# Order of the three-term split-precision matmuls inside the shared `gemm` helper

A Trainium2 kernel in Tile, reviewed for correctness before it was run.

## The reference

~~~python
import math, functools
import jax, jax.numpy as jnp
from jax import lax
import numpy as np
D_MODEL = 1024
BATCH = 1
SEQ = 1024
DEPTH = 1
DEC_BATCH = 8
DEC_SEQ = 4
PAST_LEN = 4096
PAGE_SIZE = 128
ATTN_WIDTH = D_MODEL // 2
HEAD_DIM = 64
N_HEADS = ATTN_WIDTH // HEAD_DIM
N_KV_HEADS = 2
GROUP = N_HEADS // N_KV_HEADS
KV_WIDTH = N_KV_HEADS * HEAD_DIM
WINDOW = 128
POOL_WIDTH = D_MODEL - ATTN_WIDTH
POOL_WINDOWS = (2, 4, 8, 16)
N_POOL_GROUPS = len(POOL_WINDOWS)
POOL_GROUP_WIDTH = POOL_WIDTH // N_POOL_GROUPS
POOL_STATE = max(POOL_WINDOWS) - 1
IN_WIDTH = ATTN_WIDTH + 2 * KV_WIDTH + POOL_WIDTH
MIX_WIDTH = ATTN_WIDTH + POOL_WIDTH
D_FF = ((8 * D_MODEL + 3 * 256 - 1) // (3 * 256)) * 256
PLE_DIM = 256
EPS = 1e-6
kernel_name = "hymba_pool_swa_sink_decoder_step"
def _rms(x, g):
    xf = x.astype(jnp.float32)
    y = xf * lax.rsqrt(jnp.mean(xf * xf, axis=-1, keepdims=True) + EPS)
    return (y * g.astype(jnp.float32)).astype(x.dtype)
def _sink_attention(q, k, v, mask, sinks):
    s = jnp.einsum('bnqhgd,bnkhd->bnhgqk', q, k).astype(jnp.float32) * (HEAD_DIM ** -0.5)
    s = jnp.where(mask[None, :, None, None], s, -jnp.inf)
    sink = sinks.astype(jnp.float32)[None, None, :, :, None, None]
    m = jnp.maximum(jnp.max(s, axis=-1, keepdims=True), sink)
    p = jnp.exp(s - m)
    denom = jnp.sum(p, axis=-1, keepdims=True) + jnp.exp(sink - m)
    w = (p / denom).astype(v.dtype)
    return jnp.einsum('bnhgqk,bnkhd->bnqhgd', w, v)
def _swa_prompt(q, k, v, sinks):
    B, S, _ = q.shape
    nb = S // WINDOW
    qb = q.reshape(B, nb, WINDOW, N_KV_HEADS, GROUP, HEAD_DIM)
    k = k.reshape(B, S, N_KV_HEADS, HEAD_DIM)
    v = v.reshape(B, S, N_KV_HEADS, HEAD_DIM)
    pad = jnp.zeros((B, WINDOW, N_KV_HEADS, HEAD_DIM), k.dtype)
    kp = jnp.concatenate([pad, k], axis=1)[:, :S]
    vp = jnp.concatenate([pad, v], axis=1)[:, :S]
    kb = jnp.concatenate([kp.reshape(B, nb, WINDOW, N_KV_HEADS, HEAD_DIM),
                          k.reshape(B, nb, WINDOW, N_KV_HEADS, HEAD_DIM)], axis=2)
    vb = jnp.concatenate([vp.reshape(B, nb, WINDOW, N_KV_HEADS, HEAD_DIM),
                          v.reshape(B, nb, WINDOW, N_KV_HEADS, HEAD_DIM)], axis=2)
    a = jnp.arange(WINDOW)[:, None]
    c = jnp.arange(2 * WINDOW)[None, :]
    d = a + WINDOW - c
    blk = jnp.arange(nb)[:, None, None]
    mask = (d >= 0)[None] & (d < WINDOW)[None] & (blk * WINDOW + c[None] - WINDOW >= 0)
    o = _sink_attention(qb, kb, vb, mask, sinks).reshape(B, S, ATTN_WIDTH)
    return o, k[:, -WINDOW:], v[:, -WINDOW:]
def _swa_sample(q, k, v, k_buf, v_buf, sinks):
    B, S, _ = q.shape
    qb = q.reshape(B, 1, S, N_KV_HEADS, GROUP, HEAD_DIM)
    k_ext = jnp.concatenate([k_buf, k.reshape(B, S, N_KV_HEADS, HEAD_DIM)], axis=1)
    v_ext = jnp.concatenate([v_buf, v.reshape(B, S, N_KV_HEADS, HEAD_DIM)], axis=1)
    j = jnp.arange(S)[:, None]
    c = jnp.arange(WINDOW + S)[None, :]
    d = j + WINDOW - c
    mask = ((d >= 0) & (d < WINDOW))[None]
    o = _sink_attention(qb, k_ext[:, None], v_ext[:, None], mask, sinks).reshape(B, S, ATTN_WIDTH)
    return o, k_ext[:, -WINDOW:], v_ext[:, -WINDOW:]
def _pool_mixer(u, prev, pos0, w_pool, pool_scale):
    B, S, C = u.shape
    P = prev.shape[1]
    ext = jnp.concatenate([prev, u], axis=1)
    cs = jnp.concatenate([jnp.zeros((B, 1, C), jnp.float32),
                          jnp.cumsum(ext.astype(jnp.float32), axis=1)], axis=1)
    pos = pos0 + jnp.arange(S)
    parts = []
    for g, w in enumerate(POOL_WINDOWS):
        sl = slice(g * POOL_GROUP_WIDTH, (g + 1) * POOL_GROUP_WIDTH)
        tot = cs[:, P + 1:P + 1 + S, sl] - cs[:, P + 1 - w:P + 1 - w + S, sl]
        cnt = jnp.minimum(w, pos + 1).astype(jnp.float32)
        parts.append(tot / cnt[None, :, None])
    mean = jnp.concatenate(parts, axis=-1)
    dlt = (mean - u.astype(jnp.float32)).astype(u.dtype).reshape(B, S, N_POOL_GROUPS, POOL_GROUP_WIDTH)
    y = jnp.einsum('bsgc,gcd->bsgd', dlt, w_pool).reshape(B, S, C) * pool_scale
    return y, ext[:, -POOL_STATE:]
def _layer(x, p, attn_fn, pool_prev, pos0, n_mix_pre, n_mix_post, n_ffn_pre, n_ffn_post,
           w_in, w_out, w_pool, pool_scale, w_gate, w_up, w_down, w_ple, w_ple_gate):
    h = _rms(x, n_mix_pre)
    z = h @ w_in
    q = z[..., :ATTN_WIDTH]
    k = z[..., ATTN_WIDTH:ATTN_WIDTH + KV_WIDTH]
    v = z[..., ATTN_WIDTH + KV_WIDTH:ATTN_WIDTH + 2 * KV_WIDTH]
    u = z[..., ATTN_WIDTH + 2 * KV_WIDTH:]
    a, k_state, v_state = attn_fn(q, k, v)
    m, pool_state = _pool_mixer(u, pool_prev, pos0, w_pool, pool_scale)
    mix = jnp.concatenate([a, m], axis=-1) @ w_out
    x = x + _rms(mix, n_mix_post)
    f = _rms(x, n_ffn_pre)
    f = (jax.nn.silu(f @ w_gate) * (f @ w_up)) @ w_down
    x = x + _rms(f, n_ffn_post)
    x = x + jax.nn.sigmoid(x @ w_ple_gate) * (p @ w_ple)
    return x, k_state, v_state, pool_state
def setup_inputs(seed: int = 0) -> dict:
    key = jax.random.key(seed)
    ks = jax.random.split(key, 24)
    f32 = jnp.float32
    def nrm(k, shape, scale):
        return jax.random.normal(k, shape, f32) * scale
    def gain(k, shape):
        return 1.0 + 0.1 * jax.random.normal(k, shape, f32)
    return {
        "x_prompt": nrm(ks[0], (BATCH, SEQ, D_MODEL), 1.0),
        "x_sample": nrm(ks[1], (DEC_BATCH, DEC_SEQ, D_MODEL), 1.0),
        "p_prompt": nrm(ks[2], (DEPTH, BATCH, SEQ, PLE_DIM), 1.0),
        "p_sample": nrm(ks[3], (DEPTH, DEC_BATCH, DEC_SEQ, PLE_DIM), 1.0),
        "cache_k": nrm(ks[4], (DEPTH, DEC_BATCH, WINDOW, N_KV_HEADS, HEAD_DIM), 1.0),
        "cache_v": nrm(ks[5], (DEPTH, DEC_BATCH, WINDOW, N_KV_HEADS, HEAD_DIM), 1.0),
        "state_pool": nrm(ks[6], (DEPTH, DEC_BATCH, POOL_STATE, POOL_WIDTH), 1.0),
        "norm_mix_pre": gain(ks[7], (DEPTH, D_MODEL)),
        "norm_mix_post": gain(ks[8], (DEPTH, D_MODEL)),
        "norm_ffn_pre": gain(ks[9], (DEPTH, D_MODEL)),
        "norm_ffn_post": gain(ks[10], (DEPTH, D_MODEL)),
        "w_in": nrm(ks[11], (DEPTH, D_MODEL, IN_WIDTH), D_MODEL ** -0.5),
        "w_out": nrm(ks[12], (DEPTH, MIX_WIDTH, D_MODEL), MIX_WIDTH ** -0.5),
        "attn_sinks": nrm(ks[13], (DEPTH, N_HEADS), 0.5),
        "w_pool": nrm(ks[14], (DEPTH, N_POOL_GROUPS, POOL_GROUP_WIDTH, POOL_GROUP_WIDTH), POOL_GROUP_WIDTH ** -0.5),
        "pool_scale": gain(ks[15], (DEPTH, POOL_WIDTH)),
        "w_gate": nrm(ks[16], (DEPTH, D_MODEL, D_FF), D_MODEL ** -0.5),
        "w_up": nrm(ks[17], (DEPTH, D_MODEL, D_FF), D_MODEL ** -0.5),
        "w_down": nrm(ks[18], (DEPTH, D_FF, D_MODEL), D_FF ** -0.5),
        "w_ple": nrm(ks[19], (DEPTH, PLE_DIM, D_MODEL), PLE_DIM ** -0.5),
        "w_ple_gate": nrm(ks[20], (DEPTH, D_MODEL, D_MODEL), D_MODEL ** -0.5),
    }
def reference(x_prompt, x_sample, p_prompt, p_sample, cache_k, cache_v, state_pool,
              norm_mix_pre, norm_mix_post, norm_ffn_pre, norm_ffn_post, w_in, w_out,
              attn_sinks, w_pool, pool_scale, w_gate, w_up, w_down, w_ple, w_ple_gate):
    yp = x_prompt
    ys = x_sample
    kp_l, vp_l, sp_l, ks_l, vs_l, ss_l = [], [], [], [], [], []
    pool_zero = jnp.zeros((x_prompt.shape[0], POOL_STATE, POOL_WIDTH), x_prompt.dtype)
    for i in range(DEPTH):
        lw = (norm_mix_pre[i], norm_mix_post[i], norm_ffn_pre[i], norm_ffn_post[i],
              w_in[i], w_out[i], w_pool[i], pool_scale[i], w_gate[i], w_up[i], w_down[i],
              w_ple[i], w_ple_gate[i])
        sinks = attn_sinks[i].reshape(N_KV_HEADS, GROUP)
        yp, kp, vp, sp = _layer(yp, p_prompt[i], functools.partial(_swa_prompt, sinks=sinks),
                                pool_zero, 0, *lw)
        attn_s = functools.partial(_swa_sample, k_buf=cache_k[i], v_buf=cache_v[i], sinks=sinks)
        ys, kss, vss, sss = _layer(ys, p_sample[i], attn_s, state_pool[i], PAST_LEN, *lw)
        kp_l.append(kp); vp_l.append(vp); sp_l.append(sp)
        ks_l.append(kss); vs_l.append(vss); ss_l.append(sss)
    k_prompt = jnp.stack(kp_l)
    v_prompt = jnp.stack(vp_l)
    pool_prompt = jnp.stack(sp_l)
    k_sample = jnp.stack(ks_l)
    v_sample = jnp.stack(vs_l)
    pool_sample = jnp.stack(ss_l)
    return (yp, ys, k_prompt, v_prompt, pool_prompt, k_sample, v_sample, pool_sample)
_drawn_inputs = setup_inputs
def setup_inputs(seed=0):
    import zlib
    import numpy as np
    out = dict(_drawn_inputs(seed))
    spreads = {}
    factors = {'attn_sinks': 8.0}
    for name, (base, spread) in spreads.items():
        noise = np.random.default_rng([zlib.crc32(name.encode()), seed]).standard_normal(out[name].shape)
        drawn = base * np.exp(spread * noise) if base else spread * noise
        out[name] = __import__('jax').numpy.asarray(drawn.astype(out[name].dtype))
    for name, factor in factors.items():
        out[name] = (out[name] * factor).astype(out[name].dtype)
    return out
~~~

## The kernel before

This version passed the check below.

Parts that the change does not touch are left out, as marked.

~~~python
from contextlib import ExitStack
import numpy as np
import concourse.bass as bass
import concourse.tile as tile
from concourse import mybir
from concourse._compat import with_exitstack
from concourse.masks import make_identity
F32 = mybir.dt.float32
F32R = mybir.dt.float32r
AF = mybir.ActivationFunctionType
ALU = mybir.AluOpType
AX = mybir.AxisListType
P = 128
D = 1024
KC = D // P
SEQ = 1024
NDEC, DSEQ = 8, 4
T = SEQ + NDEC * DSEQ
G = 3
N = T // G
NS = (N,) * G
OFF = tuple(N * g for g in range(G + 1))
NX = N
TB = 3
WIN = 128
NB = SEQ // WIN
PW = (2, 4, 8, 16)
PST = 15
FFC = 22
SLAB = 4
NSLAB = FFC // SLAB
REST = FFC - SLAB * NSLAB
AHEAD = 3
DG_AT = 8
LOOK = 4
PLE = 256
EPS = 1e-6
NEG = -1.0e30
UPRE = 16
UEXT = PST + DSEQ
ULEN = UPRE + SEQ + NDEC * UEXT
W_PAIRS = 4
W_RAW = 3
WARM = 9
A_SLOTS = 30
# ... lines 46 to 78 left out
):
    nc = tc.nc
    te, ve, se, ge = nc.tensor, nc.vector, nc.scalar, nc.gpsimd
    cpool = ctx.enter_context(tc.tile_pool(name="cpool", bufs=1))
    wpool = ctx.enter_context(tc.tile_pool(name="wpool", bufs=1))
    apool = ctx.enter_context(tc.tile_pool(name="apool", bufs=1))
    spool = ctx.enter_context(tc.tile_pool(name="spool", bufs=2))
    psum = ctx.enter_context(tc.tile_pool(name="psum", bufs=8, space=bass.MemoryType.PSUM))
    dpool = ctx.enter_context(tc.tile_pool(name="dpool", bufs=1, space=bass.MemoryType.DRAM))
    cnt = [0]
    def nm(s):
        cnt[0] += 1
        return f"{s}{cnt[0]}"
    def act_tile(shape, dt=F32, s="a"):
        return apool.tile(shape, dt, tag="a", bufs=A_SLOTS, name=nm(s))
    def half(g, dt=F32, s="h"):
        return act_tile([P, 4, NS[g]], dt, s)
    pinned = [False]
    def mt(out, src):
        ins = te.transpose(out, src, ident)
        if pinned[0]:
            tc.keep_in_program_order(ins)
    def mm(*args, **kw):
        ins = te.matmul(*args, **kw)
        if pinned[0]:
            tc.keep_in_program_order(ins)
    def bank():
        return psum.tile([P, 512], F32, tag="b", name=nm("b"))
    def tmp(n, s="t", dt=F32):
        return spool.tile([P, n], dt, tag="tmp", bufs=6, name=nm(s), padded_shape=[P, NX])
    def const(shape, src=None, s="c", dt=F32):
        t = cpool.tile(shape, dt, name=nm(s))
        if src is not None:
            nc.scalar.dma_start(t, src)
        return t
    gn = const([P, 4, KC], gains)
    ones = const([P, P])
    ve.memset(ones, 1.0)
    psc, skp, skd = const([P, 4]), const([P, 8]), const([P, 2])
    ident = const([P, P])
    make_identity(nc, ident)
    diag = const([P, TB, P])
    lap = TB * P - N
    for i in range(TB - 1):
        ge.tensor_copy(diag[:, i, :], ident)
    ge.memset(diag[:, TB - 1, :], 0.0)
    ge.tensor_copy(diag[:, TB - 1, : P - lap], ident[:, lap:])
    marks = const([P, 64])
    lead2, odd = marks[:, 0:4], marks[:, 4:5]
    ge.tensor_tensor(lead2, ident[:, 0::32], ident[:, 1::32], op=ALU.add)
    ge.tensor_tensor(odd, ident[:, 1:2], ident[:, 33:34], op=ALU.add)
    ge.tensor_tensor(odd, odd, ident[:, 65:66], op=ALU.add)
    ge.tensor_tensor(odd, odd, ident[:, 97:98], op=ALU.add)
    ge.tensor_scalar(odd, odd, -1.0, None, op0=ALU.mult)
    ones_r = const([P, P], dt=F32R)
    ge.tensor_copy(ones_r, ones)
    epst = const([P, 1])
    ge.memset(epst, EPS)
    plan = []
    fixed = [False]
    def fix(ins):
        if fixed[0]:
            tc.keep_in_program_order(ins)
    def split(hi, lo, src):
        fix(se.copy(hi, src))
        fix(ve.tensor_tensor(lo, src, hi.bitcast(F32), op=ALU.subtract))
    raws, pairs = {}, {}
    def w_load(j):
        if j >= len(plan) or j in raws:
            return
        src, shape = plan[j]
        t = wpool.tile(shape, F32, tag="wr", bufs=W_RAW, name=nm("wr"))
        nc.sync.dma_start(t, src)
        raws[j] = t
    def w_tile(shape, s):
        return wpool.tile(shape, F32R, tag="wp", bufs=2 * W_PAIRS, name=nm(s))
    def w_split(j):
        if j >= len(plan) or j in pairs:
            return
        w_load(j)
        shape = plan[j][1]
        hi, lo = w_tile(shape, "wh"), w_tile(shape, "wl")
        split(hi, lo, raws[j])
        pairs[j] = (hi, lo)
    lazy = [False]
    def weights(j, ahead=W_PAIRS - 1):
        for i in range(j, j + (0 if lazy[0] else ahead) + 1):
            w_split(i)
            w_load(i + 1)
        return pairs[j]
    def add_plan(src, shape):
        plan.append((src, shape))
        return len(plan) - 1
    U0 = [add_plan(w_in[6 + c], [P, KC, P]) for c in range(4)]
    WK = add_plan(w_in[0], [P, KC, P])
    WV = add_plan(w_in[1], [P, KC, P])
    WQ = [add_plan(w_in[2 + c], [P, KC, P]) for c in range(4)]
    WOP = [add_plan(w_out_a[1, j], [P, 4, 256]) for j in range(2)]
    WOA, WO = [[], []], [[None] * 4, [None] * 4]
    for j in range(2):
        WOA[0].append(add_plan(w_out_a[0, j], [P, 4, 256]))
        WO[0] += [add_plan(w_out_b[2 * j + i], [P, KC, P]) for i in range(2)]
    WOA[1] = [add_plan(w_out_a[0, j], [P, 4, 256]) for j in range(2)]
    WO[1] += [add_plan(w_out_b[m], [P, KC, P]) for m in range(4)]
    ITEMS = []
    def item(kind, *js):
        ITEMS.append((kind, js))
        return len(ITEMS) - 1
    def direct_item(src, shape=(P, KC, P)):
        return item("direct", add_plan(src, list(shape)))
    def half_item(src):
        return item("half", add_plan(src, [P, KC, P]))
    def small_item(src):
        return item("small", add_plan(src, [P, 2, 256]))
    def seven_items(a1, a2, small=None):
        jg = direct_item(a1)
        more = () if small is None else (small_item(small),)
        ju = half_item(a2)
        return (jg, ju, item("sums", jg, ju), *more)
    STEPS = []
    def step(kind, *args):
        STEPS.append((kind, args))
    def s_one(s, i):
        c = SLAB * s + i
        step("one", s, i, (direct_item(w_gu[c, 0]), direct_item(w_gu[c, 1])))
    def s_pair(s, i):
        c = SLAB * s + i
        step("pair", s, i, seven_items(w_gu[c, 0], w_gu[c, 1]))
    def s_dn_one(s, *ts):
        for t in ts:
            step("dn_one", s, t, direct_item(w_dn[s, t // 2, t % 2]))
    def s_dn_pair(s, j):
        step("dn_pair", s, j, seven_items(w_dn[s, j, 0], w_dn[s, j, 1]))
    def s_dn_rest(*gs):
        step("dn_rest", gs, [direct_item(w_dl[j], (P, REST, 512)) for j in range(2)])
    for s in range(AHEAD):
        for i in range(SLAB):
            s_one(s, i)
            if s:
                s_dn_one(s - 1, i)
    step("spill")
    for s in range(NSLAB):
        for i in range(SLAB):
            s_pair(s, i)
            if s == 0 and i < 2:
                s_dn_one(AHEAD - 1, 2 * i, 2 * i + 1)
                if i == 1:
                    step("spill_sums")
            if s and i in (1, 2):
                s_dn_pair(s - 1, i - 1)
    s_pair(NSLAB, 0)
    s_pair(NSLAB, 1)
    step("reload")
    for j in range(2):
        s_dn_pair(NSLAB - 1, j)
    step("combine")
    for s in range(AHEAD, NSLAB):
        for i in range(SLAB):
            s_one(s, i)
            if s > AHEAD:
                s_dn_one(s - 1, i)
            if (s, i) == (AHEAD, 1):
                s_dn_rest(0, 1)
    for i in range(REST):
        s_one(NSLAB, i)
        s_dn_one(NSLAB - 1, 2 * i, 2 * i + 1)
    for i in range(KC // 2):
        step("ple_pair", i, seven_items(w_pg[2 * i], w_pg[2 * i + 1], w_ple[i]))
        if i == 0:
            s_dn_rest(2)
    LATE = (6, 7, *range(6))
    wp = STEPS[-1][1][1][3]
    for m in LATE:
        if m < 6 and m % 2 == 0:
            wp = small_item(w_ple[m // 2])
        step("ple_one", m, wp, direct_item(w_pg[m]))
    made = {}
    def two_in_one(shape):
        t = w_tile([P, 2, shape[1] * shape[2]], "w2")
        return tuple(t[:, h, :].rearrange("p (a b) -> p a b", a=shape[1]) for h in range(2))
    def need(k, ahead=LOOK):
        for i in range(len(made), min(k + ahead + 1, len(ITEMS))):
            kind, js = ITEMS[i]
            if kind == "direct":
                w_split(js[0])
                made[i] = pairs[js[0]]
            elif kind == "half":
                w_load(js[0])
                hl = two_in_one([P, 4, P])
                split(*hl, raws[js[0]][:, 4:8, :])
                made[i] = hl
            elif kind == "small":
                w_load(js[0])
                hl = two_in_one([P, 2, 256])
                split(*hl, raws[js[0]])
                made[i] = hl
            else:
                made[i] = w_sums(*(raws[ITEMS[j][1][0]] for j in js))
            for kind, js in ITEMS[i + 1 : i + 3]:
                if kind != "sums":
                    w_load(js[0])
        return made[k]
    def gemm(ps, ops, start=True, stop=True):
        last = len(ops) - 1
        for i, (wh, wl, xh, xl) in enumerate(ops):
            mm(ps, wh, xh, start=start and i == 0, stop=False)
            mm(ps, wh, xl, start=False, stop=False)
            mm(ps, wl, xh, start=False, stop=stop and i == last)
    def ops8(w, xs):
        wh, wl = w
        return [
            (wh[:, k, :], wl[:, k, :], xs[k // 4][0][:, k % 4, :], xs[k // 4][1][:, k % 4, :])
            for k in range(KC)
        ]
    def rstd_first(acc):
        n = acc.shape[1]
        sm = bank()
        for i in range(TB):
            at = min(i * P, n - P)
            mm(sm[:, i : i + 1], acc[:, at : at + P], ones[:, 0:1], start=True, stop=True)
        sd = spool.tile([P, TB], F32, tag="sd", name=nm("sd"))
        fix(se.activation(sd, sm[:, :TB], AF.Sqrt, bias=epst, scale=1.0 / D))
        fix(ve.reciprocal(sd, sd))
        hl = spool.tile([P, 2, TB], F32R, tag="hl", name=nm("hl"))
        fix(ve.tensor_copy(hl[:, 0], sd))
        fix(ve.tensor_tensor(hl[:, 1], sd, hl[:, 0].bitcast(F32), op=ALU.subtract))
        dgs = []
        dg2 = act_tile([P, 2, TB, P], F32R, "dg")
        for h in range(2):
            dg = dg2[:, h]
            fix(
                ve.tensor_tensor(
                    dg, diag, hl[:, h].bitcast(F32).unsqueeze(2).to_broadcast([P, TB, P]), op=ALU.mult
                )
            )
            dgs.append(dg.rearrange("p i k -> p (i k)"))
        yield 6, 14
        ps = bank()
        for h in range(2):
            mm(ps[:, :n], ones_r, dgs[h][:, :n], start=h == 0, stop=h == 1)
        return ps[:, :n]
    def rstd_steps(acc, wait=14, keep=lambda ins: ins):
        w = acc.shape[1] // 4
        sm = bank()
        for j in range(4):
            mm(sm[32 * j : 32 * j + 32, :w], ones[:, :32], acc[:, j * w : (j + 1) * w], start=True, stop=True)
        t = act_tile([P, DG_AT + 6 * w], F32R, "dg")[:, DG_AT:]
        dg, hi, v = t[:, : 4 * w], t[:, 4 * w : 5 * w], t[:, 5 * w :]
        sd = spool.tile([P, w], F32, tag="sw", name=nm("sw"))
        keep(se.activation(sd, sm[:, :w], AF.Sqrt, bias=epst, scale=1.0 / D))
        keep(ve.reciprocal(sd, sd))
        keep(ve.tensor_copy(hi, sd))
        keep(ve.scalar_tensor_tensor(v, hi.bitcast(F32), odd, sd, op0=ALU.mult, op1=ALU.add))
        lead = lead2.unsqueeze(2).to_broadcast([P, 4, w])
        part = v.bitcast(F32).unsqueeze(1).to_broadcast([P, 4, w])
        keep(ve.tensor_tensor(dg.rearrange("p (i k) -> p i k", i=4), lead, part, op=ALU.mult))
        yield 6, wait
        ps = bank()
        mm(ps[:, : 4 * w], ones_r, dg, start=True, stop=True)
        return ps[:, : 4 * w]
    def acc_rows():
        t = act_tile([P, 4, NX], s="acc")
        return [t[:, g, : NS[g]] for g in range(G)]
    def sum_halves(sqs, acc, eng=ve):
        a, b = sqs
        fix(eng.tensor_tensor(a, a, b, op=ALU.add))
        fix(eng.tensor_tensor(a[:, 0:2, :], a[:, 0:2, :], a[:, 2:4, :], op=ALU.add))
        fix(eng.tensor_tensor(acc, a[:, 0, :], a[:, 1, :], op=ALU.add))
    def bc4(r):
        return r.unsqueeze(1).to_broadcast([P, 4, r.shape[1]])
    def load(dst, src):
        tc.keep_in_program_order(nc.sync.dma_start(dst, src))
    tc.keep_in_program_order(se.activation(const([P, 1]), epst, AF.Sqrt))
    warm = bank()
    for _ in range(WARM):
        te.matmul(warm[:, :P], ones, ones, start=True, stop=True)
    xr = {}
    def x_load(g, h, n=1):
        xr[g, h] = half(g, s="xr")
        for c in range(0, 4, 4 // n):
            cs = slice(c, c + 4 // n)
            k = slice(4 * h + c, 4 * h + c + 4 // n)
            load(xr[g, h][:, cs, :], x[:, k, OFF[g] : OFF[g + 1]])
    xs, acc1, r1 = [[None] * 2 for _ in range(G)], acc_rows(), [None] * G
    def x_low(g, h, *cs):
        hi, lo = xs[g][h]
        for c in cs:
            gc = gn[:, 0, 4 * h + c : 4 * h + c + 1]
            fix(
                ve.scalar_tensor_tensor(
                    lo[:, c, :], xr[g, h][:, c, :], gc, hi[:, c, :].bitcast(F32), op0=ALU.mult, op1=ALU.subtract
                )
            )
    def x_operand(g, h, lows=4):
        xs[g][h] = half(g, F32R), half(g, F32R)
        for c in range(4):
            gc = gn[:, 0, 4 * h + c : 4 * h + c + 1]
            fix(se.activation(xs[g][h][0][:, c, :], xr[g, h][:, c, :], AF.Identity, scale=gc))
            if c < lows:
                x_low(g, h, c)
    def x_squares(g, *hs):
        for h in hs:
            fix(se.activation(xr[g, h], xr[g, h], AF.Square))
    def x_sums(g):
        sum_halves([xr[g, h] for h in range(2)], acc1[g])
    def u_load(c, h):
        j = U0[c]
        if h == 0:
            shape = plan[j][1]
            raws[j] = act_tile(shape) if c == 3 else wpool.tile(shape, F32, tag="wr", bufs=W_RAW, name=nm("wr"))
        load(raws[j][:, 4 * h : 4 * h + 4, :], plan[j][0][:, 4 * h : 4 * h + 4, :])
    def u_split(c, h):
        j = U0[c]
        if h == 0:
            pairs[j] = w_tile(plan[j][1], "wh"), w_tile(plan[j][1], "wl")
        split(*(t[:, 4 * h : 4 * h + 4, :] for t in pairs[j]), raws[j][:, 4 * h : 4 * h + 4, :])
    u_load(0, 0)
    x_load(0, 0, 4)
    for c in range(1, 3):
        u_load(c, 0)
    x_load(0, 1)
    u_load(3, 0)
    for c in range(2):
        u_load(c, 1)
    x_load(1, 0)
    for c in range(2, 4):
        u_load(c, 1)
    x_load(1, 1)
    fixed[0] = True
    u_split(0, 0)
    x_operand(0, 0)
    for c in range(1, 4):
        u_split(c, 0)
    x_operand(0, 1)
    for c in range(2):
        u_split(c, 1)
    x_load(2, 0)
    x_operand(1, 0)
    for c in range(2, 4):
        u_split(c, 1)
    x_squares(0, 0, 1)
    x_sums(0)
    x_operand(1, 1, 2)
    x_squares(1, 0)
    x_load(2, 1)
    for dst, src in ((psc, pscale), (skp, sink_p), (skd, sink_d)):
        load(dst, src)
    wpl = wpool.tile([P, 4, P], F32, tag="wr", bufs=W_RAW, name="wpl")
    nc.sync.dma_start(wpl, w_pool)
    mixp, mixa = [None] * G, [None] * G
    def mix_tiles(g):
        return half(g, F32R, "mh"), half(g, F32R, "ml")
    wpl2 = act_tile([P, 2, 4, P], F32R)
    wplh, wpll = wpl2[:, 0], wpl2[:, 1]
    sts = act_tile([P, 8 * NDEC * PST + 4 * 16 + 4 * PST])
    n = 4 * NDEC * PST
    stt, pso = (sts[:, i * n : (i + 1) * n].rearrange("p (c b t) -> p c b t", c=4, t=PST) for i in range(2))
    pfx = sts[:, 2 * n : 2 * n + 64].rearrange("p (c t) -> p c t", c=4)
    ppo = sts[:, 2 * n + 64 :].rearrange("p (c t) -> p c t", c=4)
    nc.scalar.dma_start(pfx, pfix)
    nc.sync.dma_start(stt, st)
    def toks(a, g):
        lo, hi = UPRE + OFF[g], UPRE + min(SEQ, OFF[g + 1])
        parts = [(a[:, lo:hi], slice(0, hi - lo))]
        if hi - lo < NS[g]:
            d = a[:, UPRE + SEQ : ULEN].rearrange("p (b t) -> p b t", t=UEXT)
            parts.append((d[:, :, PST:], slice(hi - lo, NS[g])))
        return parts
    def like(a, v):
        return a.rearrange("p (b t) -> p b t", t=DSEQ) if len(v.shape) == 3 else a
    us, ups = [], {}
    for c in range(4):
        ue = act_tile([P, ULEN])
        ge.memset(ue[:, 0:UPRE], 0.0)
        us.append(ue)
    def u_decode(c):
        return us[c][:, UPRE + SEQ : ULEN].rearrange("p (b t) -> p b t", t=UEXT)
    def u_prod(c, g, h):
        if h == 0:
            ups[c, g] = bank()
        ps = ups[c, g][:, : NS[g]]
        wh, wl = pairs[U0[c]]
        xh, xl = xs[g][h]
        if g:
            gemm(ps, [(wh[:, 4 * h + k, :], wl[:, 4 * h + k, :], xh[:, k, :], xl[:, k, :]) for k in range(4)], h == 0, h == 1)
            return
        second, third = [(wh, xl), (wl, xh)][:: -1 if (c, h) == (0, 0) else 1]
        for k in range(4):
            mm(ps, wh[:, 4 * h + k, :], xh[:, k, :], start=h == 0 and k == 0, stop=False)
            mm(ps, second[0][:, 4 * h + k, :], second[1][:, k, :], start=False, stop=False)
        for k in range(4):
            mm(ps, third[0][:, 4 * h + k, :], third[1][:, k, :], start=False, stop=h == 1 and k == 3)
    def u_evict(c, g):
        for v, cols in toks(us[c], g):
            fix(ve.tensor_tensor(v, like(ups[c, g][:, cols], v), like(r1[g][:, cols], v), op=ALU.mult))
    def u_norm(steps, g):
        try:
            next(steps)
        except StopIteration as e:
            fix(se.copy(acc1[g], e.value))
            r1[g] = acc1[g]
    pinned[0] = True
    norms = [None] * G
    norms[0] = rstd_first(acc1[0])
    for h in range(2):
        for c in range(4):
            u_prod(c, 0, h)
    u_prod(0, 1, 0)
# ... lines 487 to 507 left out
    for c in range(4):
        fix(se.copy(u_decode(c)[:, :, 0:PST], stt[:, c]))
    fixed[0] = False
    for c in range(4):
        u_evict(c, 1)
# ... lines 513 to 558 left out
    PROJ = [WK, WV, *WQ]
    for i, j in enumerate(PROJ):
        qkv.append(act_tile([P, T]))
        for g in range(G) if j != WQ[-1] else (2, 0):
# ... lines 563 to 612 left out
    def softmax(*parts):
        scale = 0.125
        held = []
        for t, nh, sk, nsk in parts:
            mx = spool.tile([P, nh], F32, tag="mx", name=nm("mx"))
            fix(ve.tensor_reduce(mx, t, axis=AX.X, op=ALU.max))
            nmx = spool.tile([P, nh], F32, tag="nmx", name=nm("nmx"))
            fix(ve.scalar_tensor_tensor(nmx, mx, -scale, nsk, op0=ALU.mult, op1=ALU.min))
            es = spool.tile([P, nh], F32, tag="es", name=nm("es"))
# ... lines 622 to 624 left out
        for (t, nh, _, _), (nmx, es) in zip(parts, held):
            se.activation(es, es, AF.Exp)
            sm = spool.tile([P, nh], F32, tag="sm", name=nm("sm"))
# ... lines 628 to 641 left out
    def scores(b, now_=True):
# ... lines 643 to 648 left out
        for c in range(4):
            i = c % at
            for q0, q1, at0, k0, n in sides:
                for kv in range(2):
                    rows = slice(64 * kv, 64 * kv + 64)
                    mm(
                        both[kv][c // at][q0:q1, i * nk + at0 : i * nk + at0 + n],
                        qT[c][rows, b * WIN + q0 : b * WIN + q1],
# ... lines 657 to 660 left out
        for kv in range(2):
            tk = t[:, 4 * kv : 4 * kv + 4, :]
            for i, ps in enumerate(both[kv]):
                tc_ = tk[:, i * at : (i + 1) * at, :]
                v = ps.rearrange("p (c k) -> p c k", k=nk)
# ... lines 666 to 692 left out
    def values(b, parts):
        ptc, ptp = parts
        sides = [(kv, slice(64 * kv, 64 * kv + 64), slice(4 * kv, 4 * kv + 4)) for kv in range(2)]
        if not b:
            o = bank()
            for kv, cols, hs in sides:
                mm(o[cols, :], vtok[:, b, cols], ptc[:, hs, :], start=True, stop=True)
            put(o, 0, WIN)
            return
        q = [slice(0, 64), slice(64, P)]
        os_ = [bank() for _ in range(2)]
        for i, v in enumerate((vmix, vtok)):
            for kv, cols, hs in sides:
                mm(os_[i][cols, :256], v[:, b, cols], ptc[:, hs, q[i]], start=True, stop=False)
        for i in range(2):
            for kv, cols, hs in sides:
                mm(os_[i][cols, :256], vtok[q[i], b - 1, cols], ptp[q[i], hs, q[i]], start=False, stop=True)
        for i in range(2):
            put(os_[i], b * WIN + 64 * i, 64)
    ckt = act_tile([P, NDEC, WIN])
    cvt = act_tile([P, NDEC, P])
    NK = 2 * WIN + NDEC * DSEQ
# ... lines 715 to 718 left out
    def dscores():
        t = act_tile([P, 2, NK])
        both = [bank() for _ in range(2)]
        sides = [(slice(64 * kv, 64 * kv + 64), ps) for kv, ps in enumerate(both)]
        for g in range(4):
            gs = slice(32 * g, 32 * g + 32)
            for rows, ps in sides:
                k = ckt[rows, 2 * g : 2 * g + 2, :].rearrange("p b w -> p (b w)")
                mm(ps[gs, : 2 * WIN], qd[rows, gs], k, start=True, stop=True)
        for rows, ps in sides:
            mm(ps[:, 2 * WIN : NK], qd[rows], kT[rows, SEQ:], start=True, stop=True)
        for kv, ps in enumerate(both):
            ve.tensor_tensor(t[:, kv, :], ps[:, :NK], dmt, op=ALU.add)
        softmax((t, 2, skd, nskd))
# ... lines 733 to 744 left out
    def dvalues(pt, o):
        n = NDEC * DSEQ
        sides = [slice(64 * kv, 64 * kv + 64) for kv in range(2)]
        for kv, cols in enumerate(sides):
            mm(
                o[cols, :P].rearrange("p (c g e) -> p c g e", c=4, g=4),
                vdec[:, cols],
                pt[:n, 4 + kv, :].rearrange("p (g c e) -> p c g e", g=4, c=4),
                start=True,
                stop=False,
            )
        for b in range(NDEC):
            g, j = b // 2, b % 2
            for kv, cols in enumerate(sides):
                mm(
                    o[cols, :P].rearrange("p (c r) -> p c r", c=4)[:, :, DSEQ * b : DSEQ * (b + 1)],
                    cvt[:, b, cols],
                    pt[:, 2 * kv + j, :].rearrange("p (g c i e) -> p g c i e", g=4, c=4, i=2)[:, g, :, j, :],
                    start=False,
                    stop=b == NDEC - 1,
                )
    def out_pool(m, g):
        wh, wl = weights(WOP[m // 2], 1)
        cols = slice((m % 2) * P, (m % 2 + 1) * P)
        ps = bank()
        hi, lo = mixp[g]
        gemm(ps[:, : NS[g]], [(wh[:, k, cols], wl[:, k, cols], hi[:, k, :], lo[:, k, :]) for k in range(4)])
        se.copy(ys[g][0][:, m, :], ps[:, : NS[g]])
    acc = acc_rows()
# ... lines 774 to 780 left out
    def out_attn(m, g):
        wh, wl = weights(WOA[g != 2][m // 2], 1)
        cols = slice((m % 2) * P, (m % 2 + 1) * P)
        ps = bank()
        hi, lo = mixa[g]
        gemm(ps[:, : NS[g]], [(wh[:, k, cols], wl[:, k, cols], hi[:, k, :], lo[:, k, :]) for k in range(4)])
        yv = ys[g][0][:, m, :]
        ve.tensor_tensor(yv, yv, ps[:, : NS[g]], op=ALU.add)
        squares_into(acc[g], yv, m == 0)
        se.activation(yv, yv, AF.Identity, scale=gn[:, 1, m : m + 1])
    def out_proj(m, g):
        w = weights(WO[g != 2][m], int(g == 2 and m < KC - 1))
        ps = bank()
        if ys[g][1] is None:
            ys[g][1] = half(g, s="y")
        gemm(ps[:, : NS[g]], ops8(w, [mixa[g], mixp[g]]))
        se.activation(ys[g][1][:, m - 4, :], ps[:, : NS[g]], AF.Identity, scale=gn[:, 1, m : m + 1])
        squares_into(acc[g], ps[:, : NS[g]], False)
    pool = [(out_pool, m, g) for h in (0, 2) for g in (2, 0, 1) for m in (h, h + 1)]
    fill = pool[:9]
# ... lines 801 to 811 left out
    td = dscores()
    fixed[0] = False
    t = scores(order[0], False)
    project(5, WQ[-1], 1)
    filler(1)
# ... lines 817 to 829 left out
    for a, b in zip(order, order[1:] + [None]):
# ... lines 831 to 835 left out
        if b is None:
            lazy[0] = False
            weights(WOA[1][0], 1)
        filler(1)
        values(a, parts)
        t = t2
    fixed[0] = False
    filler(len(fill))
    x1 = [[None] * 2 for _ in range(G)]
    for g in (2, 0, 1):
# ... lines 846 to 848 left out
    x1d = [[dpool.tile([P, 4, NS[g]], F32, name=nm("x1d")) for _ in range(2)] for g in range(G)]
# ... lines 850 to 853 left out
    def turn(n):
        now[0] += n
        for ch in [ch for ch in chains if ch[2]] or list(chains):
            while ch in chains and ch[1] <= now[0]:
                try:
                    load, wait = next(ch[0])
# ... lines 860 to 863 left out
                ch[1] = dve[0] + wait
    def chain(steps, wait=0, alone=False):
        chains.append([steps, now[0] + wait, alone])
    def finish(ch_list):
# ... lines 868 to 871 left out
    def ffn_steps(g):
        r = yield from rstd_steps(acc[g])
        for yh, xh in zip(ys[g], x1[g]):
            ve.tensor_tensor(yh, yh, bc4(r), op=ALU.mult)
            ve.tensor_tensor(xh, xh, yh, op=ALU.add)
            se.activation(yh, xh, AF.Square)
            yield 20, 0
        yield 0, 13
# ... lines 880 to 912 left out
    fsd = [dpool.tile([P, 4, N], F32, name=nm("fsd")) for _ in range(2)]
# ... lines 914 to 1035 left out
    def do_pair(s, i, items):
        t = {}
        def done(which, c):
            t[which] = c
            if which in ("C11", "C12"):
                se.activation(c, c, AF.Silu)
            if which == "C21" and i == 0:
                finish(list(chains))
                for g in (0, 1) if s < NSLAB else ():
                    hidf[g] = half(g, s="hf")
            for g, a, b in ((0, "C21", "C11"), (1, "C22", "C12")):
                if which == ("C21", "C12")[g]:
                    if s < NSLAB:
                        ve.tensor_tensor(hidf[g][:, i, :], t[a], t[b], op=ALU.mult)
                    else:
                        ve.tensor_tensor(t[a], t[a], t[b], op=ALU.mult)
                        hid_put(g, s, i, t[a])
        if s < NSLAB and i == SLAB - 1:
            chain(h_first(), 6)
        seven(items, f7, done)
        if s < NSLAB and i == SLAB - 1:
            chain(h_rest(), 6)
    def do_one(s, i, items):
# ... lines 1059 to 1075 left out
    def do_dn_one(s, t, it):
        wh, wl = need(it)
        hi, lo = hid[2, s]
        for r in range(2):
            ps = bank()
            gemm(ps[:, :N], [(wh[:, 2 * c + r, :], wl[:, 2 * c + r, :], hi[:, c, :], lo[:, c, :]) for c in range(SLAB)])
            turn(12)
            o_add(2, 4 * (t % 2) + 2 * (t // 2) + r, ps[:, :N])
    accp = {}
    def do_dn_pair(s, j, items):
# ... lines 1086 to 1094 left out
        ):
            w = need(which)
            w = w if h is None else w[h] if which == is_ else quarter(w, h)
            xh, xl = h7[x]
            if at not in accp:
                accp[at] = half(0, s="ap")
            for r in range(2):
                ps = bank()
                gemm(ps[:, :N], [(w[0][:, 2 * c + r, :], w[1][:, 2 * c + r, :], xh[:, c, :], xl[:, c, :]) for c in range(2)])
                turn(6)
                o = accp[at][:, 2 * j + r, :]
# ... lines 1106 to 1109 left out
    def do_combine():
        finish(list(chains))
        fixed[0] = False
        for a, b in ((2, 1), (1, 6), (7, 1), (1, 5), (1, 3), (4, 7), (7, 5)):
            ve.tensor_tensor(accp[a], accp[a], accp[b], op=ALU.add)
# ... lines 1115 to 1118 left out
    osd = [dpool.tile([P, 4, N], F32, name=nm("osd")) for _ in range(2)]
# ... lines 1120 to 1144 left out
    x2d = [[dpool.tile([P, 4, NS[g]], F32, name=nm("x2d")) for _ in range(2)] for g in range(2)]
    acc3 = []
    def do_dn_rest(gs, its):
        if not acc3:
            acc3.extend(acc_rows())
        for g in gs:
            hi, lo = hid[g, NSLAB]
            for m in range(KC):
                wh, wl = need(its[m // 4], 1)
                cols = slice((m % 4) * P, (m % 4 + 1) * P)
                ps = bank()
                gemm(ps[:, :N], [(wh[:, c, cols], wl[:, c, cols], hi[:, c, :], lo[:, c, :]) for c in range(REST)])
                turn(6)
                squares_into(acc3[g], o_add(g, m, ps[:, :N]), m == 0)
# ... lines 1159 to 1163 left out
    def x2_steps(g, operand):
# ... lines 1165 to 1168 left out
        for h in range(2):
            yh, xh = os_[g][h], x2[g][h]
            ve.tensor_tensor(yh, yh, bc4(r), op=ALU.mult)
            for c in range(4):
                k = 4 * h + c
                ve.scalar_tensor_tensor(
                    xh[:, c, :], yh[:, c, :], gn[:, 3, k : k + 1], xh[:, c, :], op0=ALU.mult, op1=ALU.add
                )
                if g == 2:
                    yield 6, 0
                elif c % 2:
                    yield 12, 0
            operand(g, h, xh)
            yield 10, 0
    def pl_load(g):
# ... lines 1184 to 1187 left out
        return raw
    def pair_operand(g, h, xh):
        nc.sync.dma_start(x2d[g][h], xh)
        if (g, h) != (1, 0):
            x27[f"B{h + 1}{g + 1}"] = f_operand(xh, g)
    def pair_steps():
        raws = [pl_load(g) for g in (0, 1)]
# ... lines 1195 to 1200 left out
    def one_steps():
        x2s[2] = []
        yield from x2_steps(2, lambda g, h, xh: x2s[2].append(f_operand(xh, g)))
        raw = pl_load(2)
        split(*pls[2], raw)
        yield 6, 0
    def embed(wp, xm, m, g, sg):
        wh, wl = need(wp)
        ph, pl = pls[g]
        cols = slice((m % 2) * P, (m % 2 + 1) * P)
        pp = bank()
        gemm(pp[:, :N], [(wh[:, k, cols], wl[:, k, cols], ph[:, k, :], pl[:, k, :]) for k in range(2)])
        turn(6)
        ve.tensor_tensor(sg, sg, pp[:, :N], op=ALU.mult)
# ... lines 1215 to 1248 left out
    for kind, args in STEPS:
        if kind == "ple_pair" and args[0] == 0:
            finish(list(chains))
            share[0] = 0.5
        do[kind](*args)
_OUTS = [
# ... lines 1255 to 1263 left out
def _layout(i):
# ... lines 1265 to 1284 left out
    out = {
# ... lines 1286 to 1299 left out
        "sink_d": np.tile(np.repeat(sinks.reshape(2, 4).T, 8, axis=0), (4, 1)),
# ... lines 1301 to 1308 left out
def kernel(**inputs):
    import concourse.bacc as _bacc
    from concourse.bass_utils import run_bass_kernel_spmd as _run
    nc = _bacc.Bacc("TRN2", target_bir_lowering=False, num_devices=1, dynamic_dma_scratch_size=1024)
    arrays, args = {}, []
    for name, a in _layout(inputs).items():
        arrays[f"in_{name}_dram"] = a
        args.append(nc.dram_tensor(f"in_{name}_dram", a.shape, mybir.dt.from_np(a.dtype), kind="ExternalInput").ap())
    for name, shape in _OUTS:
        args.append(nc.dram_tensor(f"out_{name}_dram", shape, F32, kind="ExternalOutput").ap())
# ... lines 1319 to 1335 left out
~~~

## The change

Each product in `gemm` is built from three float32r terms per contraction chunk: high·high, high·low and low·high. The new version takes the chunks two at a time, the later of the two first. For each pair it issues both high·high terms, then both high·low terms, then both low·high terms, so the low parts are needed a little later than before. The set of products, the destination and the one start and one stop per group stay the same.

~~~diff
--- before.py
+++ after.py
@@ -278,13 +278,17 @@
                 if kind != "sums":
                     w_load(js[0])
         return made[k]
     def gemm(ps, ops, start=True, stop=True):
-        last = len(ops) - 1
-        for i, (wh, wl, xh, xl) in enumerate(ops):
-            mm(ps, wh, xh, start=start and i == 0, stop=False)
-            mm(ps, wh, xl, start=False, stop=False)
-            mm(ps, wl, xh, start=False, stop=stop and i == last)
+        n = 2
+        todo = []
+        for i in range(0, len(ops), n):
+            part = ops[i : i + n][::-1]
+            todo += [(wh, xh) for wh, wl, xh, xl in part]
+            todo += [(wh, xl) for wh, wl, xh, xl in part]
+            todo += [(wl, xh) for wh, wl, xh, xl in part]
+        for i, (w, x) in enumerate(todo):
+            mm(ps, w, x, start=start and i == 0, stop=stop and i == len(todo) - 1)
     def ops8(w, xs):
         wh, wl = w
         return [
             (wh[:, k, :], wl[:, k, :], xs[k // 4][0][:, k % 4, :], xs[k // 4][1][:, k % 4, :])
~~~

## The check

The check is the build for the chip, then a run in the instruction-level simulator with its race detector on. The run must end, and the outputs must be finite and agree with the reference within bounds. The ways it can end:

A. it passes
B. a data race: two accesses to the same memory (SBUF, PSUM or DRAM) that nothing orders, a PSUM bank conflict among them
C. a semaphore race: a wait that different increments can meet, or an increment or clear that is not ordered with a wait and can change what the wait sees
D. deadlock or hang: instructions wait on each other for ever, whether the build finds the cycle, the simulator stops, or the run times out
E. NaN or inf turns up in an output or on the way
F. wrong values: finite, but they differ from the reference by more than the check allows
G. a read of memory that was never written or still holds another tile's data, or an access out of bounds
H. the build refuses the kernel: no space, an operand or instruction that the hardware rules do not allow, or a check of the builder such as low-precision accumulation
I. the chip stops the program with an error

## The review, before the run

**Term coverage.** `todo` takes `ops[i : i + n][::-1]` for i = 0, 2, 4, and so on, and adds three terms per element. Eight chunks give 24 matmuls, four give 12, and two (`embed`, `do_dn_rest` with REST = 22 − 20 = 2, `do_dn_pair`) give 6. These are the old counts. An odd length would leave a one-element part, which also works. Reversal acts on the whole tuple, so `wh` of chunk k still meets `xh` and `xl` of the same chunk.

**Start and stop.** `start=start and i == 0` marks the first matmul issued, although it is now chunk 1. `stop` marks the last one issued. Every matmul of a call writes the same `ps` range, so where the call starts the group the first one overwrites all of that range and the rest add to it. The PSUM page of the Trainium skill says a start clears the written-bits of the bank over the quadrants it writes. With exactly one start per group, no partial sum is lost. In `u_prod` with g > 0, the h = 0 call starts without stopping and the h = 1 call continues without a start, as before.

**Python details.** `n`, `w` and `x` are local to `gemm`, so the outer `x` input and the other `n` are untouched. `ops` must now support slicing. Every visible caller passes a list, as does `ops8`. The old body already called `len(ops)`, so a generator was never possible.

**Operands written before they are read.** `x_operand(1, 1, 2)` leaves two low chunks for a later `x_low`. Each `gemm` call is emitted whole, and the old call read the same chunks. Any writer that preceded the old call therefore precedes the new one, and Tile adds the semaphores for the new first reader.

**Slots and deadlock.** This place deserves the least trust.
- `need` looks four items ahead. Five direct items would take 10 `wp` slots, while `2 * W_PAIRS` is 8. Some look-ahead splits therefore wait for a matmul that is emitted after them.
- A new cycle would need a matmul early in a group to wait for a slot that a later matmul of the same group frees.
- Within one call, a weight pair is read from the first part to the last in both versions. The call needs every one of its operands in either order.
- In `ops8`, activation tiles change at chunk 4. The parts (0,1), (2,3), (4,5), (6,7) never cross that point, so the first half is still finished before the second is touched.
- No bank is allocated inside `gemm`, so the order in which tag `b` tiles are first written is unchanged.
- When `pinned[0]` is set, `keep_in_program_order` pins the new emission order. Every dependency of those matmuls is emitted earlier, or is a slot wait outside the group.

**Races.** The only writer of the bank during a group is TensorE. Evictions (`se.copy`, `ve.tensor_tensor`, `o_add`) are emitted after the call and depend on the last write. Weight slots are released after all readers, whichever reader is now last. No manual semaphore is involved.

**Build rules.** Shapes, dtypes, partition ranges and the 352-column width (1056 / 3) are the same, within one 512-column bank. float32r operands still come from rounding writers. No new tile is made, so space is unchanged.

**Numerics.** The same products are added in float32 in another order. That changes results by rounding only, about 1e-7 relative per sum. The dropped low·low term was dropped before as well. No input to `Sqrt`, `Exp` or a reciprocal changes enough to create a NaN.

**Hidden parts.** `seven`, `f7`, `project` and `do_one` are not shown in full. They could break only by passing `ops` entries that depend on order inside a call, and nothing in the visible callers suggests that.

A 94%, B 1%, C 0.5%, D 2%, E 0.3%, F 1%, G 0.4%, H 0.7%, I 0.1%.

Forecast: A

## The result

The version passed the check. It also gave the right result on a Trainium2 chip.

## Why

The version passed the check and gave the right result on a Trainium2 chip. No run with a part left out is shown, so what follows rests on reading the code together with that result.

**One start per group.** The riskiest line is `start=start and i == 0`. Here `i` counts over the flat list `todo`, so it is 0 exactly once per call, at the first matmul issued. Because of `[::-1]`, that matmul is chunk 1's high·high term in any call with two or more chunks.

The output range is the same for every matmul of the call. Where the call starts the group, the first one overwrites it and the rest add; in a call without a start all of them add. The PSUM page of the Trainium skill says a start clears the written-bits of the bank over the quadrants written, and later matmuls add where the bit is set.

The near slip is to leave the start tied to chunk 0. Chunk 0's high·high term is now second, so it would have overwritten chunk 1's product and left wrong sums, unless the simulator stopped earlier at the first matmul, which would have had no start (not run). A start at the head of every part would have kept only the last two chunks of a call with more than two, unless the simulator stopped earlier (not run).

**One stop per group.** `stop=stop and i == len(todo) - 1` also counts in `todo`. With eight chunks there are 24 entries and the stop falls on index 23. With `len(ops) - 1`, it would have fallen on index 7, in the middle of the group. What that would do here is not run.

**Groups made of two calls.** `u_prod` with g > 0 calls `gemm` with `h == 0, h == 1` as start and stop. The first call starts without stopping, and the second stops without starting. The reordering stays inside each call of four chunks, so the first issued matmul of the whole group still carries the start.

**Operand pairing.** The slice `part` holds whole tuples. Each of the three list expressions unpacks the same tuple, so `wh` of a chunk always meets `xh` or `xl` of that chunk. Reversing only the weights would have mixed chunks and given wrong values (not run).

**Slots and progress.** In code order, `need` comes first and may emit look-ahead splits. The `gemm` that reads the current pair comes after. Five direct items would use ten `wp` tiles against `2 * W_PAIRS` = 8 slots, so a look-ahead split can stand earlier in code than the matmuls that free its slot. There the waiter is the split, and the holder is the current pair with its readers. Those readers depend on writers emitted before them, and that holds in either order.

For the first two chunks the old order was hh, hl, lh, hh, hl, lh. The new one is hh, hh, hl, hl, lh, lh. The first low weight is needed at matmul 5 where it was needed at matmul 3. Chunk 1's high parts are needed at matmul 1 where they were needed at matmul 4. In the callers shown, the two chunks of a part read the same weight tiles and the same activation tiles, so neither chunk holds a slot that the other's operands wait for. The change can move a wait, and the passing run shows that no cycle arose.

In `ops8` the activation tile changes between chunk 3 and chunk 4. Parts of two never straddle that point.

**Races.** Inside a call only TensorE writes the bank. The eviction is emitted after the call, and Tile derives its wait from the accesses, whichever matmul is last. `keep_in_program_order` in `mm` pins the new order where `pinned[0]` is set.

**Numerics.** The same products are summed in another order in float32 PSUM.

**Not settled.** The size of the change in error, the waits that really occur, and any gain in time are not shown.

## On a chip

The chip run came out right, so nothing is left open for that run. In general, a mistake in which matmul carries the start can give wrong numbers and no error on the chip, so only a comparison with a reference shows it; this rests on the PSUM page of the Trainium skill. Whether float32r sums round on the chip as in the simulator rests on nothing shown.

## The review in hindsight

The forecast was right. The deciding step was "`start=start and i == 0` marks the first matmul issued, although it is now chunk 1". It ties the flag to issue order rather than to the chunk number, which is a link that a reordering can quietly break. The step on slots was also sound: it counted ten tiles against eight slots and named the cycle to look for, an early matmul of a group that waits for a slot which a later one frees. That both orders need the same operands would not by itself exclude such a cycle.

One statement is looser than it looks. The figure "about 1e-7 relative per sum" can be meant only against the size of the partial sums, not against a result that nearly cancels, and no run shown measures it. The conclusion does not depend on the figure, since only the order of the same terms changed.

## What to carry to other kernels

When the order of matmuls in an accumulation group changes, check that the start flag follows the first matmul issued and not the first index of the data. Check also that the first matmul issued in the group covers the output range of the later ones that add to it, and that a group made of several calls still starts once. For slots, compare when each operand is first needed and last read. Check that no writer of an operand which is now needed earlier waits, directly or behind other work on its engine, for a slot that a matmul of the same call frees; a writer that is emitted before the call can still wait in this way.
